# A change to a kernel

A Trainium2 kernel in raw Bass. Each change is traced through the code before it is run; then its result is given, and at the end why.

## The inputs

From the reference program:

~~~python
D_MODEL = 1024
BATCH = 1
SEQ = 256
DEPTH = 2
GRID_W = 64
CTX_LEN = 256
WIN_H = 8
WIN_W = 16
HD_A = 64
H_A = D_MODEL // 2 // HD_A
H_B = 4
DV_B = D_MODEL // 2 // H_B
DK_B = DV_B // 2
MLSTM_CHUNK = 64
HD_C = 128
H_C = D_MODEL // HD_C
KV_C = max(H_C // 4, 1)
Q_BLOCK = 128
ROPE_THETA = 10000.0
N_EXPERTS = 16
N_GROUPS = 4
EXP_PER_GROUP = N_EXPERTS // N_GROUPS
TOP_K = 2
D_FF_EXPERT = D_MODEL // 2
N_EVEN = (DEPTH + 1) // 2
N_ODD = DEPTH // 2
D_MIX = H_A * HD_A + H_B * DV_B
SIZES_EVEN = (H_A * HD_A, H_A * HD_A, H_A * HD_A,
              H_B * DK_B, H_B * DK_B, H_B * DV_B, H_B * DV_B, 4 * H_B)
D_IN_EVEN = sum(SIZES_EVEN)
SIZES_ODD = (H_C * HD_C, KV_C * HD_C, KV_C * HD_C)
D_IN_ODD = sum(SIZES_ODD)
EPS = 1e-6
NEG_BIG = -1e30
N_HEADS = 8
HEAD_DIM = 128
N_KV_HEADS = 2
ROPE_FRACTION_DIV = 4
ROPE_THETA_2 = 500000.0
IDX_HEADS = 8
IDX_DIM = 64
TOPK_MAX = 256
CONF_WIDTH = D_MODEL
CONF_KERNEL = 31
SC_WIDTH = D_MODEL
SC_KERNEL = 3
FFN_DIM = 2816
def setup_inputs(seed=0):
    out = dict(first_inputs(seed))
    for name, value in second_inputs(seed + 1).items():
        if name != "x":
            out[name + "_2"] = value
    return out
def setup_inputs(seed=0):
    import zlib
    import numpy as np
    out = dict(_drawn_inputs(seed))
    spreads = {}
    factors = {'na_q_norm_g': 8.0,
     'na_k_norm_g': 7.615,
     'na_rpb': 8.0,
     'gqa_q_norm_g': 5.25,
     'gqa_k_norm_g': 5.199,
     'q_norm_g_2': 5.98,
     'k_norm_g_2': 5.862,
     'conf_conv_b_2': 4.98,
     'conf_ln_b_2': 8.0,
     'ffn_conv_b_2': 4.958}
    for name, (base, spread) in spreads.items():
        noise = np.random.default_rng([zlib.crc32(name.encode()), seed]).standard_normal(out[name].shape)
        drawn = base * np.exp(spread * noise) if base else spread * noise
        out[name] = __import__('jax').numpy.asarray(drawn.astype(out[name].dtype))
    for name, factor in factors.items():
        out[name] = (out[name] * factor).astype(out[name].dtype)
    return out
~~~

## The kernel

This version passes the check below. Parts that the changes do not touch are left out, as marked.

~~~python
from contextlib import ExitStack
import numpy as np
import concourse.bass as bass
from concourse import mybir
F32 = mybir.dt.float32
BF16 = mybir.dt.bfloat16
ALU = mybir.AluOpType
ACT = mybir.ActivationFunctionType
AX = mybir.AxisListType.X
P = 128
D = 1024
KT = D // P
RING = 3
COLS = 512
EPS = 1e-6
BIG = 1e30
S_LAT = 256
S_CTX = 256
LT = S_LAT // P
CT = S_CTX // P
GRID_W = 64
ROWS = S_LAT // GRID_W
H_A, HD_A = 8, 64
H_B, DK_B, DV_B = 4, 64, 128
# ... lines 25 to 29 left out
N_EXP, N_GROUPS, EPG = 16, 4, 4
# ... lines 31 to 33 left out
CONF_K, SC_K = 31, 3
IDX_H, IDX_D = 8, 64
TOPK = 64
WIDTHS = [[128] * 4 + [96] * 5 + [64] * 7, [96] * 4 + [64] * 12]
FIXED = 3
# ... lines 39 to 44 left out
        self.sem = sem
        self.n = 0
def build(nc, A, out):
    ctx = ExitStack()
    serial = [0]
    def sb(stack, name, shape, dt=F32):
        serial[0] += 1
        return stack.enter_context(nc.sbuf_tensor(name, shape, dt))
    def signal(name):
        return Signal(ctx.enter_context(nc.semaphore(name)))
    bank = [ctx.enter_context(nc.psum_tensor(f"bank{i}", [P, COLS], F32)) for i in range(8)]
    ring = [sb(ctx, f"ring{i}", [P, KT * COLS]) for i in range(RING)]
    x = sb(ctx, "x", [P, 4, D])
    hT = sb(ctx, "hT", [P, KT, 512])
    ident = sb(ctx, "ident", [P, P])
    ones = sb(ctx, "ones", [P, P])
# ... lines 61 to 64 left out
    stage_done = signal("stage_done")
# ... lines 66 to 80 left out
    chunks = [0]
    block = ctx.enter_context(nc.Block())
# ... lines 83 to 90 left out
            def _(eng):
                if before:
                    eng.wait_ge(stage_done.sem, before)
                fn(eng)
                eng.drain()
                eng.sem_inc(stage_done.sem, 1)
# ... lines 97 to 104 left out
        def end(self):
            stage_done.n += self.members
    def chunk(n):
        return ring[n % RING]
    def stream(parts):
        n0 = chunks[0]
# ... lines 111 to 129 left out
    used_at = {}
# ... lines 131 to 152 left out
        for dst, src in pairs:
            eng.dma_start(dst, src).then_inc(sig.sem, 16)
            sig.n += 16
    st = Stage()
    @st.scalar
    def _(act):
        load(act, cond_landed, [(cond[:, :, :], A["cond"]), (fold[:, :], A["fold"])])
        load(act, x_landed, [(x[:, CT:CT + LT, :], A["x"][0].rearrange("(m p) d -> p m d", p=P)),
                             (x[:, 0:CT, :], A["ctx"][0].rearrange("(m p) d -> p m d", p=P))])
        load(act, mod_params_landed,
             [(gcols[:, :, 0, :], A["norm_mix_cols"].rearrange("l p k -> p l k")),
              (gcols[:, :, 1, :], A["norm_ffn_cols"].rearrange("l p k -> p l k")),
              (bcols[:, :, :], A["ada_b_cols"].rearrange("l p k -> p l k"))])
    @st.gpsimd
    def _(pool):
        pool.memset(silu_c[:, :, :], 0.0)
        pool.memset(ident[:, :], 0.0)
        pool.memset(ones[:, :], 1.0)
        pool.memset(eps_col[:, :], EPS)
        pool.drain()
        pool.affine_select(out=ident[:, :], in_=ident[:, :], compare_op=ALU.not_equal, fill=1.0,
                           base=0, pattern=[[-1, P]], channel_multiplier=1)
# ... lines 175 to 262 left out
            def _(sp):
                load(sp, params_landed,
                     [(router_w[:, :, :], A["router_w_wide"].rearrange("p (k n) -> p k n", k=KT)),
                      (router_b[:, :], A["router_b"].unsqueeze(0).to_broadcast([P, N_EXP])),
                      (na_gain[:, 0:1], A["na_q_gain"]), (na_gain[:, 1:2], A["na_k_gain"]), (na_window[:, :], A["window"]),
                      (ml_gb[:, :], A["mlstm_gate_b"].to_broadcast([P, 16])),
                      (g_gain[:, 0, :], A["gqa_q_norm_g"].to_broadcast([P, HD_C])),
                      (g_gain[:, 1, :], A["gqa_k_norm_g"].to_broadcast([P, HD_C])),
                      (g_rope[:, :, :, :], A["rope_grid"])])
# ... lines 272 to 341 left out
        nt = len(tiles)
# ... lines 343 to 351 left out
            def _(pe):
                for i in range(nt):
                    pe.wait_ge(rows_scaled.sem, r0 + i + 1)
                    for k in range(KT):
                        mm = pe.transpose(bank[2 * i + k // 4][:, (k % 4) * P:(k % 4 + 1) * P], xn[:, i, k * P:(k + 1) * P],
                                          ident[:, :])
                        if k % 4 == 3:
                            mm.then_inc(bank_full.sem, 1)
# ... lines 360 to 389 left out
    def moe(l, tiles, gateb, extra, extra_free):
        widths = WIDTHS[l]
        first_row = [sum(widths[:e]) for e in range(N_EXP)]
        nt = len(tiles)
        n_tok = nt * P
        h_rows = nc.dram_tensor(f"moe_h{l}", (n_tok, D), F32, kind="Internal").ap()
        y_rows = nc.dram_tensor(f"moe_y{l}", (sum(widths), D), F32, kind="Internal").ap()
        SA, SB = 64, 32
        def sem(name):
            return ctx.enter_context(nc.semaphore(f"{name}{l}"))
        with ExitStack() as mem:
# ... lines 401 to 416 left out
            h_stored = sem("h_stored")
# ... lines 418 to 434 left out
            def halves(j):
                b = buffers[j % N_BUF]
                which = order[j][0]
                return [b[:, h * 2048:(h + 1) * 2048].rearrange("p (k n) -> p k n", k=4 if which == "up" else 2)
                        for h in range(2)]
            def load_weights(sp, j, at):
                which, e, half = order[j]
                for h, dst in enumerate(halves(j)):
                    src = ((w1, w3)[h] if which == "up" else w2)[at].rearrange("o (t p) n -> p (o t) n", p=P)
                    src = src[:, 4 * half:4 * half + 4, :] if which == "up" else src[:, 2 * h:2 * h + 2, :]
                    sp.dma_start(dst, src).then_inc(w_landed[j % N_BUF], 16)
            @block.sync
            def _(sp):
                sp.wait_ge(stage_done.sem, extra_free)
                for j in range(N_BUF):
                    if j >= len(extra):
                        used, value = used_at[n0 + j - len(extra) - RING]
                        sp.wait_ge(used.sem, value)
                    load_weights(sp, j, slice(order[j][1], order[j][1] + 1))
# ... lines 454 to 464 left out
            picks_ready, idx_made, idx_ready = sem("picks_ready"), sem("idx_made"), sem("idx_ready")
            experts_ready = sem("experts_ready")
            hs_landed = [sem("hs_landed_even"), sem("hs_landed_odd")]
            hs_turned, hg_ready = sem("hs_turned"), sem("hg_ready")
            up_done, down_done = sem("up_done"), sem("down_done")
            wide_kept, rest_kept = sem("wide_kept"), sem("rest_kept")
            hidden_turned, silu_done, hidT_ready = sem("hidden_turned"), sem("silu_done"), sem("hidT_ready")
            ye_ready, dest_ready = sem("ye_ready"), sem("dest_ready")
# ... lines 473 to 485 left out
            def n_passes(eng):
                return eng.value_load(passes[0:1, 0:1], min_val=1, max_val=n_tok // SA)
# ... lines 488 to 499 left out
                    def freed(j):
                        which_was, e_was, half_was = order[(j - N_BUF) % n_w]
                        back = 0 if j >= N_BUF else 1
                        if which_was == "up":
                            sp.wait_ge(up_done, p * 32 + (2 * e_was + half_was + 4 - 32 * back))
                        else:
                            sp.wait_ge(down_done, p * parts[N_EXP] + (parts[e_was + 1] + 4 - parts[N_EXP] * back))
# ... lines 507 to 515 left out
            def _(pe):
                def landed(p, j):
                    pe.wait_ge(w_landed[j % N_BUF], p * (n_w // N_BUF * 32) + (j // N_BUF + 1) * 32)
                def rows_landed(p, e):
                    pe.wait_ge(hs_landed[e % 2], p * 128 + (e // 2 + 1) * 16)
# ... lines 521 to 565 left out
                def down(p, e):
# ... lines 567 to 610 left out
            def _(pool):
                pool.wait_ge(h_stored, 16 * nt)
                with pool.Fori(0, n_passes(pool)) as p:
                    pool.wait_ge(idx_ready, p + 1)
                    for e in range(N_EXP):
                        S = widths[e]
# ... lines 617 to 634 left out
            def _(act):
                def finish(p, e):
# ... lines 637 to 656 left out
                with act.Fori(0, n_passes(act)) as p:
                    for e in range(N_EXP + 1):
                        if e:
                            act.wait_ge(hidden_turned, p * N_EXP + (e + 1))
                            last = act.activation(sgT[:, 0:4 * SA].rearrange("p (k s) -> p k s", k=4),
                                                  bank[4][:, :].rearrange("p (k w s) -> p w k s", k=4, w=2)[:, 0],
                                                  ACT.Silu)
                            if rest[e - 1] == SA:
                                last = act.activation(sgT[:, 4 * SA:].rearrange("p (k s) -> p k s", k=4),
                                                      bank[5][:, :].rearrange("p (k w s) -> p w k s", k=4, w=2)[:, 0],
                                                      ACT.Silu)
                            elif rest[e - 1] == SB:
                                last = act.activation(
# ... lines 670 to 672 left out
                            last.then_inc(silu_done, 1)
                        if e < N_EXP:
                            act.wait_ge(up_done, p * 32 + (2 * e + 5))
                            act.wait_ge(hidden_turned, p * N_EXP + (e + 1))
                            act.activation(upped[:, 0:COLS], bank[2][:, :], ACT.Copy).then_inc(wide_kept, 1)
# ... lines 678 to 688 left out
            def _(dve):
                def take_rows(p, e):
                    dve.wait_ge(up_done, p * 32 + (2 * e + 1))
                    for half in range(2):
                        dve.wait_ge(hs_turned, p * 32 + (2 * e + half + 5))
                        dve.tensor_copy(hg[:, e % 2, 4 * half:4 * half + 4, 0:widths[e]],
                                        bank[half][:, 0:4 * widths[e]].rearrange("p (k s) -> p k s", k=4))\
                            .then_inc(hg_ready, 1)
                def take_rest(p, e):
                    dve.wait_ge(up_done, p * 32 + (2 * e + 5))
                    dve.wait_ge(hidden_turned, p * N_EXP + (e + 1))
                    dve.tensor_copy(upped[:, COLS:COLS + 8 * rest[e]], bank[3][:, 0:8 * rest[e]]).then_inc(rest_kept, 1)
                def multiply(p, e):
                    dve.wait_ge(silu_done, p * N_EXP + (e + 1))
                    dve.wait_ge(down_done, p * parts[N_EXP] + (parts[e] + 4))
                    last = dve.tensor_tensor(hidA[:, :, :], sgT[:, 0:4 * SA].rearrange("p (k s) -> p k s", k=4),
                                             bank[4][:, :].rearrange("p (k w s) -> p w k s", k=4, w=2)[:, 1], ALU.mult)
                    if rest[e] == SA:
                        last = dve.tensor_tensor(hidB[:, :].rearrange("p (k s) -> p k s", k=4),
                                                 sgT[:, 4 * SA:].rearrange("p (k s) -> p k s", k=4),
                                                 bank[5][:, :].rearrange("p (k w s) -> p w k s", k=4, w=2)[:, 1], ALU.mult)
                    elif rest[e] == SB:
                        last = dve.tensor_tensor(
# ... lines 712 to 714 left out
                    last.then_inc(hidT_ready, 1)
                def spread(table, n):
# ... lines 717 to 721 left out
                with dve.Fori(0, n_passes(dve)) as p:
# ... lines 723 to 726 left out
                    ins.then_inc(picks_ready, 1)
                    dve.wait_ge(idx_made, p + 1)
                    dve.tensor_copy(idx[:, :], bank[7][:, 0:N_EXP]).then_inc(idx_ready, 1)
# ... lines 730 to 735 left out
                    dve.tensor_reduce(expert[:, :], whose[:, :, :], AX, ALU.max).then_inc(experts_ready, 1)
                    spread(tables[:, 0, :], first)
                    spread(tables[:, 1, :], width)
                    dve.tensor_scalar(held[:, 0, :, :], rank[:, :, :], 0.0, None, ALU.is_ge)
                    dve.tensor_tensor(held[:, 1, :, :], rank[:, :, :], width[:, :, :], ALU.is_lt)
                    dve.tensor_scalar(wgt_now[:, :, :], width[:, :, :], -1.0, None, ALU.add)
                    dve.drain()
                    dve.tensor_tensor(wgt_now[:, :, :], rank[:, :, :], wgt_now[:, :, :], ALU.min)
# ... lines 744 to 749 left out
                    dve.tensor_tensor(wgt_now[:, :, :], wgt[:, :, :], held[:, 0, :, :], ALU.mult)
                    dve.tensor_tensor(rank[:, :, :], rank[:, :, :], width[:, :, :], ALU.subtract)
                    dve.drain()
                    take_rows(p, 0)
                    for e in range(N_EXP):
                        if e:
                            multiply(p, e - 1)
                        if e < N_EXP - 1:
                            take_rows(p, e + 1)
                        if rest[e]:
                            take_rest(p, e)
                    multiply(p, N_EXP - 1)
                    for i, m in enumerate(tiles):
                        dve.wait_ge(yg_landed[i], p * 32 + 32)
                        dve.wait_ge(yg_scaled, p * nt + (i + 1))
                        dve.scalar_tensor_tensor(yg(i, 0), yg(i, 1), wgt_now[:, i, 1:2], yg(i, 0),
                                                 ALU.mult, ALU.add)
                        dve.drain()
                        dve.tensor_tensor(yg(i, 0), yg(i, 0), gateb[:, 1, int(m < CT), :], ALU.mult)
                        dve.drain()
                        dve.tensor_tensor(x[:, m, :], yg(i, 0), x[:, m, :], ALU.add).then_inc(yg_added, 1)
            st.end()
            ring_free.n += 1
# ... lines 773 to 778 stand in the diff
        r0, g0 = route_made.n, route_picked.n
        n_tok = nt * P
        part = sb(mem, f"r_part{l}", [P, n_tok])
        warm = sb(mem, f"r_warm{l}", [P, 1])
        sc = sb(mem, f"r_sc{l}", [P, nt, N_EXP])
        sel = sb(mem, f"r_sel{l}", [P, nt, N_EXP])
        pair = sb(mem, f"r_pair{l}", [P, nt * N_GROUPS, 6])
        gs = sb(mem, f"r_gs{l}", [P, nt * N_GROUPS])
        best = sb(mem, f"r_best{l}", [P, nt])
        hots = sb(mem, f"r_hots{l}", [P, 2, nt, N_EXP])
        hot, hot2 = hots[:, 0], hots[:, 1]
        tie = sb(mem, f"r_tie{l}", [P, N_EXP])
        fuller = sb(mem, f"r_fuller{l}", [P, N_EXP, N_EXP])
        at = sb(mem, f"r_at{l}", [P, 2, nt])
        inverse = sb(mem, f"r_inverse{l}", [P, 3, N_EXP])
        prio = sb(mem, f"r_prio{l}", [P, N_EXP])
        before = sb(mem, f"r_before{l}", [P, P])
# ... lines 796 to 800 left out
        st = Stage()
        @st.gpsimd
        def _(pool):
            pool.iota(prio[:, :], pattern=[[-1, N_EXP]], base=N_EXP, channel_multiplier=0,
                      allow_small_or_imprecise_dtypes=True)
            pool.iota(iota[:, :], pattern=[[1, P]], base=0, channel_multiplier=0,
                      allow_small_or_imprecise_dtypes=True)
            pool.iota(tie[:, :], pattern=[[-1, N_EXP]], base=N_EXP, channel_multiplier=0,
                      allow_small_or_imprecise_dtypes=True)
            for w in dict.fromkeys(widths):
                a, n = widths.index(w), widths.count(w)
                pool.iota(tables[:, 0, a:a + n], pattern=[[w, n]], base=sum(widths[:a]), channel_multiplier=0,
                          allow_small_or_imprecise_dtypes=True)
# ... lines 814 to 817 left out
            pool.iota(token[:, :], pattern=[[P, nt]], base=0, channel_multiplier=1,
                      allow_small_or_imprecise_dtypes=True)
            pool.affine_select(out=before[:, :], in_=ones[:, :], compare_op=ALU.is_gt, fill=0.0,
                               base=0, pattern=[[1, P]], channel_multiplier=-1)
            pool.drain()
            pool.sem_inc(route_made.sem, 1)
        @st.tensor
        def _(pe):
# ... lines 826 to 847 left out
            pe.matmul(bank[7][:, 0:nt * N_EXP], ones[:, :], every, start=True, stop=True).then_inc(bank_full.sem, 1)
        @st.scalar
        def _(act):
            act.activation(warm[:, :], ones[:, 0:1], ACT.Sigmoid)
            act.wait_ge(bank_full.sem, f0 + LOGITS)
            act.activation(part[:, :], bank[0][:, 0:n_tok], ACT.Copy).then_inc(act_out.sem, 1)
# ... lines 854 to 856 left out
            for j in range(2 * nt):
# ... lines 858 to 860 left out
                if j % 2:
                    m = j // 2
                    act.wait_ge(bank_free_act.sem, b0 + j + 1)
                    act.dma_start(h_rows[m * P:(m + 1) * P, :], h_tok[:, m, :]).then_inc(h_stored, 16)
        @st.vector
        def _(dve):
# ... lines 867 to 891 left out
            hg = pair[:, :, 0].rearrange("p (m g) -> p m g", g=N_GROUPS)
# ... lines 893 to 971 left out
    def heads_and_attention(gates, early, wo_landed, extra):
        with ExitStack() as mem:
# ... lines 974 to 1004 left out
            def sig(name):
                return ctx.enter_context(nc.semaphore(f"e_{name}"))
# ... lines 1007 to 1056 left out
            def _(sp):
                sp.wait_ge(stage_done.sem, allocated)
                load(sp, bias_landed, loads)
# ... lines 1060 to 1067 left out
            def _(sp):
                sp.wait_ge(val_full, 8)
                sp.wait_ge(hm_ready, 1)
                load(sp, wo_landed, [(early[:, 0:KT * COLS].rearrange("p (k n) -> p k n", k=KT),
                                      rows(A["even_w_out"][0])[:, :, 0:COLS])])
# ... lines 1073 to 1083 left out
            DENSE, MAX, KEYS, VALS = bank[0:2], bank[2], bank[3:6], bank[6:8]
            S, T, O = bank[2:4], bank[4:6], bank[6]
# ... lines 1086 to 1420 left out
                def weigh(n, j):
                    h, r = runs[n]
                    q = 4 * n + j
                    cols = span(r, j)
                    dve.scalar_tensor_tensor(e_t[:, q % 2, cols], MAX[:, cols], colc[:, j, 0, r * 4 + h:r * 4 + h + 1],
                                             cap_of(r, j).rearrange("p b c -> p (b c)"), ALU.subtract, ALU.max)\
                        .then_inc(exp_in, 1)
# ... lines 1428 to 1602 left out
            def _(sp):
                sp.wait_ge(stage_done.sem, allocated)
                load(sp, wo_landed, [(wt[1], rows(A["even_w_out"][0])[:, :, COLS:2 * COLS])])
# ... lines 1606 to 1655 left out
    def odd_mixer(gates):
        with ExitStack() as mem:
# ... lines 1658 to 1670 left out
            def sig(name):
                return ctx.enter_context(nc.semaphore(f"g_{name}"))
# ... lines 1673 to 1698 left out
            DENSE, S, T, O = bank[0:2], bank[2:4], bank[4], bank[5]
# ... lines 1700 to 1969 left out
        before = stage_done.n
        def issue():
            @block.sync
            def _(sp):
                sp.wait_ge(stage_done.sem, before)
                load(sp, second_landed, loads)
        small["issue"] = issue
    def hybrid_layers(spare):
        PAD = 32
# ... lines 1979 to 1998 left out
        weighed = spare[:, 1, 0, :].rearrange("p (b n) -> p b n", b=2)
# ... lines 2000 to 2020 left out
        def sig(name):
            return ctx.enter_context(nc.semaphore(f"y_{name}"))
# ... lines 2023 to 2042 left out
        n0 = chunks[0]
# ... lines 2044 to 2057 left out
        parts = []
# ... lines 2059 to 2119 left out
        S, T, O = bank[4:6], bank[6], bank[7]
        st = Stage()
# ... lines 2122 to 2471 left out
        def _(dve):
# ... lines 2473 to 2536 left out
            def keep(l, s):
# ... lines 2538 to 2543 left out
                dst, pad = (glu, PAD) if kind == "a" else (cx, 2)
# ... lines 2545 to 2575 left out
            def tap(l, k):
# ... lines 2577 to 2579 left out
                for f in range(KT):
                    src = glu[:, f, PAD - (CONF_K - 1) + k:PAD - (CONF_K - 1) + k + S_LAT]
# ... lines 2582 to 2631 left out
            def merge(l, s):
# ... lines 2633 to 2636 left out
                for half in range(2):
                    f = 4 * c + 2 * half
                    b = bank[p + half][:, :].rearrange("p (f t) -> p f t", f=2)
                    dst = merged[:, f:f + 2, :] if kind == "at" else weighed[:, half, :].rearrange("p (f t) -> p f t", f=2)
# ... lines 2641 to 2649 left out
                else:
                    dve.sem_inc(freed_dve, 1)
            def up(l, c):
# ... lines 2653 to 2719 left out
        def _(pool):
# ... lines 2721 to 2723 left out
            pool.sem_inc(pads_zero, 1)
            for l in range(2):
                sw = small[l]["sw"]
                sem, value = freed_at(l, ("c", 3))
                pool.wait_ge(sem, value)
                sem, value = freed_at(l, ("cb", 1))
                pool.wait_ge(sem, value)
# ... lines 2731 to 2741 left out
                pool.sem_inc(short_done, 1)
        st.end()
        @block.sync
        def _(sp):
            for c in range(2):
                for i in range(LT):
                    sp.wait_ge(out_ready, or0 + 2 * c + i + 1)
                    sp.dma_start(out[0, i * P:(i + 1) * P, c * COLS:(c + 1) * COLS],
                                 x[:, CT + i, c * COLS:(c + 1) * COLS]).then_inc(out_landed, 16)
            sp.wait_ge(out_landed, ol0 + 64)
    def first_layer(l, gates, extra):
        extra_free = [stage_done.n]
        if l:
            modulated(modc[l], 0, list(range(4)))
            odd_mixer(gates)
        else:
# ... lines 2758 to 2764 stand in the diff
        begin()
        gates = [None, sb(ctx, "gateb1", [P, 2, 1, D])]
        with ExitStack() as mem:
            gates[0] = sb(mem, "gateb0", [P, 2, 2, D])
            first_layer(0, gates, chunk_buffers(mem, 0))
        load_second_block(ctx)
        with ExitStack() as mem:
            first_layer(1, gates, chunk_buffers(mem, 1))
        hybrid_layers(gates[1])
    program()
    ctx.close()
def constants():
# ... lines 2777 to 2795 left out
def layouts(i):
    a = {n: i[n] for n in ("x", "ctx", "ada_w", "ada_b", "even_w_in", "even_w_out", "na_rpb", "mlstm_gate_b",
                           "mlstm_norm_g", "odd_w_in", "odd_w_out", "gqa_q_norm_g", "gqa_k_norm_g",
                           "router_b", "exp_w1", "exp_w3", "exp_w2", "w_in_2", "q_norm_g_2", "k_norm_g_2",
                           "w_attn_out_2", "w_conf_out_2", "w_sc_out_2", "w_o_2", "w_up_2", "w_down_2")}
    def cols(v):
# ... lines 2802 to 2818 left out
def kernel(**inputs):
# ... lines 2820 to 2822 left out
    arrays, A = {}, {}
    for name, a in layouts({n: np.asarray(v) for n, v in inputs.items()}).items():
        arrays[f"in_{name}"] = a
        A[name] = nc.dram_tensor(f"in_{name}", a.shape, mybir.dt.from_np(a.dtype), kind="ExternalInput").ap()
# ... lines 2827 to 2830 left out
~~~

## The check

Each version is built for the chip and then run in the instruction-level simulator with its race detector on. The run must end, and the outputs must be finite and agree with the reference within bounds. A version can fail by a data race, a semaphore race, a deadlock, NaN or inf, wrong values, a read of memory that it has not written, or a refusal by the build. The simulator fills memory that was never written with NaN and refuses most reads of bytes that still belong to an earlier tile. The race detector takes semaphore waits and drains, with what follows from them, as order. Queue order serves between TensorE's matmuls and transposes, except in the row-tile case below; on another engine it does not order a compute instruction's write after an earlier compute instruction's read, whatever the distance. It also counts as data races, when nothing orders them, two engines on one PSUM bank and 32-partition quadrant, reads included; two matmuls from different row tiles of one tiling mode into one bank and quadrant; and two Pool instructions in which different Q7 cores both read or both write the same 16 partitions, the cores being counted from each operand's start partition. A wait on an engine's compute instruction covers its earlier compute instructions. Most reads of SBUF or PSUM bytes last written under another tensor's name are refused, padding included.

## Change 1, to the kernel above

~~~diff
--- before.py
+++ after.py
@@ -773,6 +773,406 @@
             chunks[0] += n_w
             for j in range(RING):
                 used_at[chunks[0] - RING + j] = (ring_free, 1)
+    def moe_summed(l, tiles, gateb, extra, extra_free):
+        widths = WIDTHS[l]
+        nt = len(tiles)
+        n_tok = nt * P
+        h_rows = nc.dram_tensor(f"moe_h{l}", (n_tok, D), F32, kind="Internal").ap()
+        SA, SB = 64, 32
+        def sem(name):
+            return ctx.enter_context(nc.semaphore(f"{name}{l}"))
+        with ExitStack() as mem:
+            rank = sb(mem, f"rank{l}", [P, nt, 2])
+            wgt = sb(mem, f"wgt{l}", [P, nt, 2])
+            width = sb(mem, f"width{l}", [P, nt, 2])
+            mine = sb(mem, f"mine{l}", [P, nt, 2, N_EXP])
+            placed = sb(mem, f"placed{l}", [P, nt * 2, N_EXP])
+            weighed = sb(mem, f"weighed{l}", [P, nt * 2, N_EXP])
+            place_of = sb(mem, f"place_of{l}", [P, N_EXP])
+            tables = sb(mem, f"tables{l}", [P, 2, N_EXP])
+            whose = sb(mem, f"whose{l}", [P, N_EXP, N_EXP])
+            expert = sb(mem, f"expert{l}", [P, N_EXP], mybir.dt.int32)
+            iota = sb(mem, f"iota{l}", [P, P])
+            passes = sb(mem, f"passes{l}", [P, 1], mybir.dt.int32)
+            h_stored = sem("h_stored")
+            h_tok = sb(mem, f"h_tok{l}", [P, nt, D])
+            n0 = chunks[0]
+            buffers = [b[:, :] for b in extra] + [chunk(n0 + r)[:, :] for r in range(RING)]
+            N_BUF = len(buffers)
+            w_landed = [sem(f"w_landed{r}_") for r in range(N_BUF)]
+            w1, w3, w2 = A["exp_w1"][l], A["exp_w3"][l], A["exp_w2"][l]
+            order = [("up", 0, 0), ("up", 0, 1)]
+            for e in range(1, N_EXP):
+                order += [("up", e, 0), ("up", e, 1), ("down", e - 1, 0)]
+            order.append(("down", N_EXP - 1, 0))
+            place = {what: j for j, what in enumerate(order)}
+            n_w = len(order)
+            def halves(j):
+                b = buffers[j % N_BUF]
+                which = order[j][0]
+                return [b[:, h * 2048:(h + 1) * 2048].rearrange("p (k n) -> p k n", k=4 if which == "up" else 2)
+                        for h in range(2)]
+            def load_weights(sp, j, at):
+                which, e, half = order[j]
+                for h, dst in enumerate(halves(j)):
+                    src = ((w1, w3)[h] if which == "up" else w2)[at].rearrange("o (t p) n -> p (o t) n", p=P)
+                    src = src[:, 4 * half:4 * half + 4, :] if which == "up" else src[:, 2 * h:2 * h + 2, :]
+                    sp.dma_start(dst, src).then_inc(w_landed[j % N_BUF], 16)
+            @block.sync
+            def _(sp):
+                sp.wait_ge(stage_done.sem, extra_free)
+                for j in range(N_BUF):
+                    if j >= len(extra):
+                        used, value = used_at[n0 + j - len(extra) - RING]
+                        sp.wait_ge(used.sem, value)
+                    load_weights(sp, j, slice(order[j][1], order[j][1] + 1))
+            route(l, mem, h_rows, h_stored, h_tok, rank, wgt, mine, placed, place_of, tables, iota, passes, nt, widths)
+            picks = sb(mem, f"picks{l}", [P, 2 * nt, P])
+            idx = sb(mem, f"idx{l}", [P, N_EXP], mybir.dt.int32)
+            step = sb(mem, f"step{l}", [P, N_EXP + 1])
+            hs = hT[:, 0:4, :].rearrange("p k t -> p (k t)").rearrange("p (b d) -> p b d", b=2)
+            hg = hT[:, 4:8, :].rearrange("p k t -> p (k t)").rearrange("p (b k s) -> p b k s", b=2, k=KT)
+            upped = sb(mem, f"upped{l}", [P, 2 * COLS])
+            sgT = sb(mem, f"sgT{l}", [P, 8 * SA])
+            hidA = sb(mem, f"hidA{l}", [P, 4, SA])
+            hidB = sb(mem, f"hidB{l}", [P, 4 * SA])
+            ye = sb(mem, f"ye{l}", [P, 2, 768])
+            lane = sb(mem, f"lane{l}", [P, 2, P])
+            lane_picks = sb(mem, f"lane_picks{l}", [P, 2, 2 * nt, P])
+            both = sb(mem, f"both{l}", [P, 2 * nt, 2, N_EXP])
+            slot_of = sb(mem, f"slot_of{l}", [P, 2, 2 * N_EXP])
+            token_no = sb(mem, f"token_no{l}", [P, n_tok])
+            spread = sb(mem, f"spread{l}", [P, 2, 2, n_tok])
+            gated = sb(mem, f"gated{l}", [P, 2, COLS])
+            picks_ready, idx_made, idx_ready = sem("picks_ready"), sem("idx_made"), sem("idx_ready")
+            experts_ready = sem("experts_ready")
+            hs_landed = [sem("hs_landed_even"), sem("hs_landed_odd")]
+            hs_turned, hg_ready = sem("hs_turned"), sem("hg_ready")
+            up_done, down_done = sem("up_done"), sem("down_done")
+            wide_kept, rest_kept = sem("wide_kept"), sem("rest_kept")
+            hidden_turned, silu_done, hidT_ready = sem("hidden_turned"), sem("silu_done"), sem("hidT_ready")
+            ye_ready, lanes_ready, slots_made, spread_ready = [sem(n) for n in (
+                "ye_ready", "lanes_ready", "slots_made", "spread_ready")]
+            summed, added, lane_made = sem("summed"), sem("added"), sem("lane_made")
+            ahead = {hs_turned: 4, hg_ready: 2, wide_kept: 1, rest_kept: 1, hidden_turned: 1, hidT_ready: 1,
+                     ye_ready: 2, up_done: 3, down_done: 4, summed: 4, added: 2}
+            routed = stage_done.n
+            rest = [w - SA for w in widths]
+            rests = [sum(r > 0 for r in rest[:e]) for e in range(N_EXP + 1)]
+            parts = [e + rests[e] for e in range(N_EXP + 1)]
+            def n_passes(eng):
+                return eng.value_load(passes[0:1, 0:1], min_val=1, max_val=n_tok // SA)
+            @block.sync
+            def _(sp):
+                sp.wait_ge(stage_done.sem, routed)
+                for s, n in ahead.items():
+                    sp.sem_inc(s, n)
+                sp.wait_ge(experts_ready, 1)
+                at = [slice(e, e + 1) for e in range(FIXED)]
+                at += [bass.ds(sp.value_load(expert[0:1, e:e + 1], min_val=0, max_val=N_EXP - 1), 1)
+                       for e in range(FIXED, N_EXP)]
+                with sp.Fori(0, n_passes(sp)) as p:
+                    def freed(j):
+                        which_was, e_was, half_was = order[(j - N_BUF) % n_w]
+                        back = 0 if j >= N_BUF else 1
+                        if which_was == "up":
+                            sp.wait_ge(up_done, p * 32 + (2 * e_was + half_was + 4 - 32 * back))
+                        else:
+                            sp.wait_ge(down_done, p * parts[N_EXP] + (parts[e_was + 1] + 4 - parts[N_EXP] * back))
+                    with sp.If_ne(sp.to_reg(p), 0):
+                        for j in range(N_BUF):
+                            freed(j)
+                            load_weights(sp, j, at[order[j][1]])
+                    for j in range(N_BUF, n_w):
+                        freed(j)
+                        load_weights(sp, j, at[order[j][1]])
+            st = Stage()
+            @st.tensor
+            def _(pe):
+                def landed(p, j):
+                    pe.wait_ge(w_landed[j % N_BUF], p * (n_w // N_BUF * 32) + (j // N_BUF + 1) * 32)
+                def rows_landed(p, e):
+                    pe.wait_ge(hs_landed[e % 2], p * 128 + (e // 2 + 1) * 16)
+                def turn_rows(p, e):
+                    S = widths[e]
+                    pe.wait_ge(added, p * 2 * N_EXP + max(2 * e - 4, 2))
+                    for half in range(2):
+                        if e == 0:
+                            pe.wait_ge(hg_ready, p * 32 + (half + 1))
+                        for k in range(4):
+                            kk = 4 * half + k
+                            mm = pe.transpose(bank[half][:, k * S:(k + 1) * S], hs[0:S, e % 2, kk * P:(kk + 1) * P],
+                                              ident[0:S, 0:S])
+                        mm.then_inc(hs_turned, 1)
+                def up(p, e, half):
+                    j = place["up", e, half]
+                    if half == 0:
+                        pe.wait_ge(hg_ready, p * 32 + (2 * e + 4))
+                        pe.wait_ge(wide_kept, p * N_EXP + (e + 1))
+                        pe.wait_ge(rest_kept, p * rests[N_EXP] + (rests[e] + 1))
+                    landed(p, j)
+                    w = halves(j)
+                    for k in range(4):
+                        kk = 4 * half + k
+                        for a in range(2):
+                            mm = pe.matmul(bank[2][SA * a:SA * a + SA, :], hg[:, e % 2, kk, 0:SA], w[a][:, k, :],
+                                           start=(kk == 0), stop=(kk == KT - 1))
+                    for k in range(4):
+                        kk = 4 * half + k
+                        if rest[e] == SA:
+                            for a in range(2):
+                                mm = pe.matmul(bank[3][SA * a:SA * a + SA, :], hg[:, e % 2, kk, SA:2 * SA], w[a][:, k, :],
+                                               start=(kk == 0), stop=(kk == KT - 1))
+                        elif rest[e] == SB:
+                            for q in range(4):
+                                mm = pe.matmul(bank[3][SB * q:SB * q + SB, 0:256], hg[:, e % 2, kk, SA:SA + SB],
+                                               w[q // 2][:, k, 256 * (q % 2):256 * (q % 2) + 256],
+                                               start=(kk == 0), stop=(kk == KT - 1))
+                    mm.then_inc(up_done, 1)
+                def turn_hidden(p, e):
+                    pe.wait_ge(wide_kept, p * N_EXP + (e + 2))
+                    pe.wait_ge(rest_kept, p * rests[N_EXP] + (rests[e + 1] + 1))
+                    pe.wait_ge(hidT_ready, p * N_EXP + (e + 1))
+                    for k in range(4):
+                        mm = pe.transpose(bank[4][:, k * P:(k + 1) * P], upped[:, k * P:(k + 1) * P], ident[:, :])
+                    for j in range(rest[e] // 16):
+                        mm = pe.transpose(bank[5][:, j * P:(j + 1) * P], upped[:, COLS + j * P:COLS + (j + 1) * P],
+                                          ident[:, :])
+                    mm.then_inc(hidden_turned, 1)
+                def down(p, e):
+                    j = place["down", e, 0]
+                    pe.wait_ge(hidT_ready, p * N_EXP + (e + 2))
+                    landed(p, j)
+                    w = halves(j)
+                    pe.wait_ge(ye_ready, p * parts[N_EXP] + (parts[e] + 2))
+                    for k in range(4):
+                        for a in range(2):
+                            mm = pe.matmul(bank[6][SA * a:SA * a + SA, :], hidA[:, k, :],
+                                           w[k // 2][:, k % 2, COLS * a:COLS * a + COLS], start=(k == 0), stop=(k == 3))
+                    mm.then_inc(down_done, 1)
+                    for k in range(4):
+                        if rest[e] == SA:
+                            for a in range(2):
+                                mm = pe.matmul(bank[7][SA * a:SA * a + SA, :], hidB[:, k * SA:(k + 1) * SA],
+                                               w[k // 2][:, k % 2, COLS * a:COLS * a + COLS],
+                                               start=(k == 0), stop=(k == 3))
+                        elif rest[e] == SB:
+                            for q in range(4):
+                                mm = pe.matmul(bank[7][SB * q:SB * q + SB, 0:256], hidB[:, k * SB:(k + 1) * SB],
+                                               w[k // 2][:, k % 2, 256 * q:256 * q + 256], start=(k == 0), stop=(k == 3))
+                    if rest[e]:
+                        mm.then_inc(down_done, 1)
+                def sum_up(p, e, i):
+                    if i == 0:
+                        pe.wait_ge(spread_ready, p * N_EXP + (e + 1))
+                        pe.wait_ge(ye_ready, p * parts[N_EXP] + (parts[e + 1] + 2))
+                    pe.wait_ge(hg_ready, p * 32 + (2 * min(e + 3, N_EXP - 1) + 4))
+                    pe.wait_ge(added, p * 2 * N_EXP + (2 * e + i + 2))
+                    t = slice(i * P, (i + 1) * P)
+                    for a in range(2):
+                        mm = pe.matmul(bank[a][:, :], spread[SA * a:SA * a + SA, e % 2, 0, t],
+                                       ye[SA * a:SA * a + SA, e % 2, 0:COLS], start=True, stop=(rest[e] == 0))
+                    if rest[e]:
+                        for q in range(4):
+                            mm = pe.matmul(bank[q // 2][:, 256 * (q % 2):256 * (q % 2) + 256],
+                                           spread[SB * q:SB * q + SB, e % 2, 1, t], ye[SB * q:SB * q + SB, e % 2, COLS:],
+                                           start=False, stop=(q % 2 == 1))
+                    mm.then_inc(summed, 1)
+                with pe.Fori(0, n_passes(pe)) as p:
+                    pe.wait_ge(picks_ready, p + 1)
+                    for i in range(2 * nt):
+                        mm = pe.matmul(bank[7][:, 0:N_EXP], picks[:, i, :], mine[:, i // 2, i % 2, :],
+                                       start=(i == 0), stop=(i == 2 * nt - 1))
+                    mm.then_inc(idx_made, 1)
+                    pe.wait_ge(lanes_ready, p + 1)
+                    for b in range(2):
+                        for i in range(2 * nt):
+                            mm = pe.matmul(bank[6][:, 32 * b:32 * b + 32], lane_picks[:, b, i, :],
+                                           both[:, i, :, :].rearrange("p a e -> p (a e)"), start=(i == 0),
+                                           stop=(i == 2 * nt - 1))
+                    mm.then_inc(slots_made, 1)
+                    rows_landed(p, 0)
+                    turn_rows(p, 0)
+                    for e in range(N_EXP):
+                        up(p, e, 0)
+                        if e < N_EXP - 1:
+                            rows_landed(p, e + 1)
+                        if e:
+                            turn_hidden(p, e - 1)
+                        if e < N_EXP - 1:
+                            turn_rows(p, e + 1)
+                        up(p, e, 1)
+                        if e >= 2:
+                            sum_up(p, e - 2, 0)
+                        if e:
+                            down(p, e - 1)
+                        if e >= 2:
+                            sum_up(p, e - 2, 1)
+                    turn_hidden(p, N_EXP - 1)
+                    sum_up(p, N_EXP - 2, 0)
+                    down(p, N_EXP - 1)
+                    sum_up(p, N_EXP - 2, 1)
+                    for i in range(nt):
+                        sum_up(p, N_EXP - 1, i)
+            @st.gpsimd
+            def _(pool):
+                for a in range(2):
+                    pool.iota(lane[:, 0, SA * a:SA * a + SA], pattern=[[1, SA]], base=0, channel_multiplier=0,
+                              allow_small_or_imprecise_dtypes=True)
+                for q in range(4):
+                    pool.iota(lane[:, 1, SB * q:SB * q + SB], pattern=[[1, SB]], base=SA, channel_multiplier=0,
+                              allow_small_or_imprecise_dtypes=True)
+                pool.iota(token_no[:, :], pattern=[[1, n_tok]], base=0, channel_multiplier=0,
+                          allow_small_or_imprecise_dtypes=True)
+                pool.drain()
+                pool.sem_inc(lane_made, 1)
+                pool.wait_ge(h_stored, 16 * nt)
+                with pool.Fori(0, n_passes(pool)) as p:
+                    pool.wait_ge(idx_ready, p + 1)
+                    for e in range(N_EXP):
+                        S = widths[e]
+                        pool.wait_ge(hs_turned, p * 32 + (2 * e + 2))
+                        pool.tensor_tensor(step[:, e:e + 1], ones[:, 0:1], ones[:, 0:1], ALU.mult)
+                        pool.indirect_dma_start(hs[0:S, e % 2, :], None, h_rows[:, :],
+                                                bass.IndirectOffsetOnAxis(idx[0:S, e:e + 1], 0))\
+                            .then_inc(hs_landed[e % 2], 16)
+                    pool.drain()
+            @st.scalar
+            def _(act):
+                def finish(p, e):
+                    act.wait_ge(summed, p * 2 * N_EXP + (2 * e + 2))
+                    act.wait_ge(down_done, p * parts[N_EXP] + (parts[e] + 5))
+                    act.activation(ye[:, e % 2, 0:COLS], bank[6][:, :], ACT.Copy).then_inc(ye_ready, 1)
+                    if rest[e]:
+                        act.wait_ge(down_done, p * parts[N_EXP] + (parts[e] + 6))
+                        act.activation(ye[:, e % 2, COLS:COLS + 8 * rest[e]], bank[7][:, 0:8 * rest[e]], ACT.Copy)\
+                            .then_inc(ye_ready, 1)
+                with act.Fori(0, n_passes(act)) as p:
+                    for e in range(N_EXP + 1):
+                        if e:
+                            act.wait_ge(hidden_turned, p * N_EXP + (e + 1))
+                            last = act.activation(sgT[:, 0:4 * SA].rearrange("p (k s) -> p k s", k=4),
+                                                  bank[4][:, :].rearrange("p (k w s) -> p w k s", k=4, w=2)[:, 0],
+                                                  ACT.Silu)
+                            if rest[e - 1] == SA:
+                                last = act.activation(sgT[:, 4 * SA:].rearrange("p (k s) -> p k s", k=4),
+                                                      bank[5][:, :].rearrange("p (k w s) -> p w k s", k=4, w=2)[:, 0],
+                                                      ACT.Silu)
+                            elif rest[e - 1] == SB:
+                                last = act.activation(
+                                    sgT[:, 4 * SA:4 * SA + 4 * SB].rearrange("p (j h s) -> p j h s", j=2, h=2),
+                                    bank[5][:, 0:256].rearrange("p (j w h s) -> p w j h s", j=2, w=2, h=2)[:, 0],
+                                    ACT.Silu)
+                            last.then_inc(silu_done, 1)
+                        if e < N_EXP:
+                            act.wait_ge(up_done, p * 32 + (2 * e + 5))
+                            act.wait_ge(hidden_turned, p * N_EXP + (e + 1))
+                            act.activation(upped[:, 0:COLS], bank[2][:, :], ACT.Copy).then_inc(wide_kept, 1)
+                        if e:
+                            finish(p, e - 1)
+            @st.vector
+            def _(dve):
+                def take_rows(p, e):
+                    dve.wait_ge(up_done, p * 32 + (2 * e + 1))
+                    for half in range(2):
+                        dve.wait_ge(hs_turned, p * 32 + (2 * e + half + 5))
+                        dve.tensor_copy(hg[:, e % 2, 4 * half:4 * half + 4, 0:widths[e]],
+                                        bank[half][:, 0:4 * widths[e]].rearrange("p (k s) -> p k s", k=4))\
+                            .then_inc(hg_ready, 1)
+                def take_rest(p, e):
+                    dve.wait_ge(up_done, p * 32 + (2 * e + 5))
+                    dve.wait_ge(hidden_turned, p * N_EXP + (e + 1))
+                    dve.tensor_copy(upped[:, COLS:COLS + 8 * rest[e]], bank[3][:, 0:8 * rest[e]]).then_inc(rest_kept, 1)
+                def multiply(p, e):
+                    dve.wait_ge(silu_done, p * N_EXP + (e + 1))
+                    dve.wait_ge(down_done, p * parts[N_EXP] + (parts[e] + 4))
+                    last = dve.tensor_tensor(hidA[:, :, :], sgT[:, 0:4 * SA].rearrange("p (k s) -> p k s", k=4),
+                                             bank[4][:, :].rearrange("p (k w s) -> p w k s", k=4, w=2)[:, 1], ALU.mult)
+                    if rest[e] == SA:
+                        last = dve.tensor_tensor(hidB[:, :].rearrange("p (k s) -> p k s", k=4),
+                                                 sgT[:, 4 * SA:].rearrange("p (k s) -> p k s", k=4),
+                                                 bank[5][:, :].rearrange("p (k w s) -> p w k s", k=4, w=2)[:, 1], ALU.mult)
+                    elif rest[e] == SB:
+                        last = dve.tensor_tensor(
+                            hidB[:, 0:4 * SB].rearrange("p (h j s) -> p j h s", h=2, j=2),
+                            sgT[:, 4 * SA:4 * SA + 4 * SB].rearrange("p (j h s) -> p j h s", j=2, h=2),
+                            bank[5][:, 0:256].rearrange("p (j w h s) -> p w j h s", j=2, w=2, h=2)[:, 1], ALU.mult)
+                    last.then_inc(hidT_ready, 1)
+                def weigh(p, e):
+                    dve.wait_ge(summed, p * 2 * N_EXP + (2 * e + 2))
+                    for b in range(1 + (rest[e] > 0)):
+                        ins = dve.tensor_scalar(spread[:, e % 2, b, :], token_no[:, :], slot_of[:, b, e:e + 1],
+                                                slot_of[:, b, N_EXP + e:N_EXP + e + 1], ALU.is_equal, ALU.mult)
+                    ins.then_inc(spread_ready, 1)
+                def add_sums(p, e, i):
+                    dve.wait_ge(summed, p * 2 * N_EXP + (2 * e + i + 5))
+                    m = tiles[i]
+                    for a in range(2):
+                        cols = slice(a * COLS, (a + 1) * COLS)
+                        ins = dve.tensor_tensor(gated[:, a, :], bank[a][:, :], gateb[:, 1, int(m < CT), cols], ALU.mult)
+                    ins.then_inc(added, 1)
+                    dve.drain()
+                    for a in range(2):
+                        cols = slice(a * COLS, (a + 1) * COLS)
+                        dve.tensor_tensor(x[:, m, cols], gated[:, a, :], x[:, m, cols], ALU.add)
+                    dve.drain()
+                with dve.Fori(0, n_passes(dve)) as p:
+                    dve.drain()
+                    for i in range(2 * nt):
+                        ins = dve.tensor_scalar(picks[:, i, :], iota[:, :], rank[:, i // 2, i % 2:i % 2 + 1],
+                                                None, ALU.is_equal)
+                    ins.then_inc(picks_ready, 1)
+                    dve.wait_ge(idx_made, p + 1)
+                    dve.tensor_copy(idx[:, :], bank[7][:, 0:N_EXP]).then_inc(idx_ready, 1)
+                    dve.tensor_tensor(whose[:, :, :], place_of[:, :].unsqueeze(1).to_broadcast([P, N_EXP, N_EXP]),
+                                      iota[:, 0:N_EXP].unsqueeze(2).to_broadcast([P, N_EXP, N_EXP]), ALU.is_equal)
+                    dve.drain()
+                    dve.tensor_tensor(whose[:, :, :], whose[:, :, :],
+                                      iota[:, 0:N_EXP].unsqueeze(1).to_broadcast([P, N_EXP, N_EXP]), ALU.mult)
+                    dve.drain()
+                    dve.tensor_reduce(expert[:, :], whose[:, :, :], AX, ALU.max).then_inc(experts_ready, 1)
+                    dve.wait_ge(lane_made, 1)
+                    for b in range(2):
+                        for i in range(2 * nt):
+                            dve.tensor_scalar(lane_picks[:, b, i, :], lane[:, b, :], rank[:, i // 2, i % 2:i % 2 + 1], None,
+                                              ALU.is_equal)
+                    dve.tensor_copy(both[:, :, 0, :], mine[:, :, :, :].rearrange("p m c e -> p (m c) e"))
+                    dve.tensor_tensor(both[:, :, 1, :], placed[:, :, :],
+                                      wgt[:, :, :].rearrange("p m c -> p (m c)").unsqueeze(2)
+                                      .to_broadcast([P, 2 * nt, N_EXP]), ALU.mult).then_inc(lanes_ready, 1)
+                    dve.tensor_tensor(weighed[:, :, :], placed[:, :, :],
+                                      tables[:, 1, :].unsqueeze(1).to_broadcast([P, 2 * nt, N_EXP]), ALU.mult)
+                    dve.drain()
+                    dve.tensor_reduce(width[:, :, :].rearrange("p m c -> p (m c)"), weighed[:, :, :], AX, ALU.add)
+                    dve.drain()
+                    dve.tensor_tensor(rank[:, :, :], rank[:, :, :], width[:, :, :], ALU.subtract)
+                    dve.drain()
+                    dve.wait_ge(slots_made, p + 1)
+                    dve.tensor_copy(slot_of[:, :, :], bank[6][:, 0:64].rearrange("p (b e) -> p b e", b=2))
+                    dve.drain()
+                    take_rows(p, 0)
+                    for e in range(N_EXP):
+                        if e:
+                            multiply(p, e - 1)
+                        if e < N_EXP - 1:
+                            take_rows(p, e + 1)
+                        if rest[e]:
+                            take_rest(p, e)
+                        if e:
+                            weigh(p, e - 1)
+                        if e >= 2:
+                            add_sums(p, e - 2, 0)
+                            add_sums(p, e - 2, 1)
+                    multiply(p, N_EXP - 1)
+                    add_sums(p, N_EXP - 2, 0)
+                    add_sums(p, N_EXP - 2, 1)
+                    weigh(p, N_EXP - 1)
+                    for i in range(nt):
+                        add_sums(p, N_EXP - 1, i)
+            st.end()
+            chunks[0] += n_w
+            for j in range(RING):
+                used_at[chunks[0] - RING + j] = (stage_done, stage_done.n)
     MAX_PASSES = 8
     def route(l, mem, h_rows, h_stored, h_tok, rank, wgt, mine, placed, place_of, tables, iota, passes, nt, widths):
         f0, a0, b0 = bank_full.n, act_out.n, bank_free_act.n
@@ -2758,7 +3158,7 @@
             even_mixer(gates, extra, extra_free)
         tiles = list(range(4)) if l == 0 else [2, 3]
         modulated(modc[l], 1, tiles)
-        moe(l, tiles, gates[l], extra, extra_free[0])
+        (moe, moe_summed)[l](l, tiles, gates[l], extra, extra_free[0])
     def chunk_buffers(mem, l):
         return [sb(mem, f"extra{l}_{i}", [P, KT * COLS]) for i in range(EXTRA)]
     def program():
~~~

### Trace

1. Hunks in order.
 - Hunk 1 adds `moe_summed`: the SBUF tiles `lane`, `lane_picks`, `both`, `slot_of`, `token_no`, `spread`, `gated` and `ye`, and the semaphores `lanes_ready`, `slots_made`, `spread_ready`, `summed`, `added`, `lane_made`.
 - PE gets a slot-table matmul into bank 6 and `sum_up` into banks 0 and 1. Act gets a new `finish`. DVE gets `weigh` and `add_sums`. Pool gets three kinds of iota. At the end `used_at` points at `stage_done`.
 - Hunk 2 makes layer 1 call `moe_summed`, layer 0 still `moe`.

2. Numbers for layer 1. `tiles=[2,3]`, so nt=2 and n_tok=256. `widths=[96]*4+[64]*12`, so `rest` is 32 for e=0..3 and 0 afterwards. `rests[16]=4`, `parts[16]=20`, n_w = 2+45+1 = 48. The value of `EXTRA` is left out, so `n_w // N_BUF` cannot be checked.

3. Slot table. `lane_picks[:, b, i, :]` is token by lane, and `both` is token by 32. The output is [128, 32] in bank 6 at columns 0:32 and 32:64. Group b=1 starts after group b=0 has finished, so clearing the bits of the bank loses no sum. Lane rows hold 0..63 twice and 64..95 four times. `lane` is written by two plus four Pool iotas over all 128 columns, then `pool.drain()` and `lane_made`; DVE waits `lane_made` >= 1. The bank 6 copy follows `slots_made`, and `down(0)` waits `hidT_ready`, which DVE raises later, after the drain. Unfilled slots get weight 0, provided `placed` holds one-hot rows; its writer is left out.

4. Do `turn_rows` and `sum_up` collide on banks 0 and 1? `added` starts at 2, and `add_sums(x,i)` brings it to 2x+i+3. `turn_rows(E)` follows `sum_up(E-4,1)`, whose add gives 2E-4. For E=4 the wait is max(4,2)=4, and for E=15 it is 26. The line `pe.wait_ge(added, p * 2 * N_EXP + max(2 * e - 4, 2))` covers it, and at the next pass E=0 asks for 32p+2, all of the earlier adds.

5. Does `sum_up` overwrite rows that DVE still reads? In loop e the last transposes are for e+1. `sum_up(e-2)` waits `hg_ready` >= 2(e+1)+4, and `take_rows(e+1)` brings the count to 2+2(e+2)=2e+6. These are equal. At the tail `min(...,15)` gives 34, the full count. This pair is ordered.

6. Between token tiles, `sum_up(x,0)` waits 2x+2, which is `add_sums(x-1,1)`. `sum_up(x,1)` waits 2x+3, which is `add_sums(x,0)`. The increment rides on the second `gated` instruction, and a wait on an engine's compute instruction covers its earlier compute instructions, so both bank reads are done.

7. Reuse of `ye` and `spread`. `summed` starts at 4, so `sum_up(x,1)` gives 2x+6. `finish(e)` and `weigh(e)` wait 2e+2, that is x=e-2, the last reader of the same parity. `sum_up(e)` waits `ye_ready` >= parts[e+1]+2, covering both copies, and `spread_ready` >= e+1. `add_sums` waits 2e+i+5, the matching count. The scalar operands in `weigh` are [128,1] columns, legal for DVE.

8. Could this cycle? In PE loop e, `sum_up(e-2,0)` needs `weigh(e-2)` and `finish(e-2)` from loop e-1, and `take_rows(e+1)`, whose transposes are issued earlier in the same loop. `sum_up(e-2,1)` needs `add_sums(e-2,0)`, which DVE reaches after `take_rest(e)` (`up(e,1)` already issued) and `weigh(e-1)` (needs `summed` of e-3). At the tail `add_sums(14,·)` follows `multiply(15)`, which `turn_hidden(15)` feeds. No cycle appears.

9. Inside `sum_up`, which part of the array does each matmul use? For a=0 the operands are `spread[0:64,...]` and `ye[0:64,...]` into bank 0. For a=1 they are partitions 64:128 into bank 1. These are two 64-row tiles, each with its own bank, so they do not meet.

10. For e=0..3 `if rest[e]:` is true and four more follow: `pe.matmul(bank[q // 2][:, 256 * (q % 2):256 * (q % 2) + 256], spread[SB * q:SB * q + SB, ...], ye[SB * q:SB * q + SB, e % 2, COLS:], ...)`.
 - q=0: SBUF partitions 0:32, bank 0, columns 0:256, output partitions 0:128.
 - q=1: SBUF partitions 32:64, bank 0, columns 256:512, output partitions 0:128.
 - q=2: partitions 64:96, bank 1, columns 0:256.
 - q=3: partitions 96:128, bank 1, columns 256:512.

 The contraction rows select the row tile, so q=0 and q=1 are different row tiles of the same 32-row mode. Both write all four quadrants of bank 0. The pair q=2, q=3 does the same in bank 1.

11. Do disjoint columns save it? The Trainium skill's PSUM page says different row tiles may not access the same bank at the same time and software must order them; it measured errors for two such writes in one bank and quadrant, and a different address in that bank still collides. Is there a wait between q=0 and q=1? The loop body holds only `pe.matmul`, and the only increment is `mm.then_inc(summed, 1)` after q=3. Queue order does not serve across row tiles of one tiling mode in one bank and quadrant, and the TensorE page describes such tiles starting about 4 ns apart. The suspicion stands. It occurs on the first `sum_up(0,0)`.

12. Are the other small matmuls of the same kind? `up` and `down` use `bank[3][SB * q:SB * q + SB, 0:256]` with contraction over all 128 partitions. Those are column tiles in separate quadrants, which may share a bank. Only `sum_up` puts different row tiles in one bank and quadrant.

13. Accumulation over the start matmul: `start=True` wrote all 512 columns, so `start=False` adds in each half. The arithmetic is right if ordered. The q=0 matmul has stop False over columns 0:256; `last_mm` has no effect on the chip, so this is secondary.

14. Space: `spread` 4 KiB, `lane_picks` 4 KiB, `gated` 4 KiB, `ye` 6 KiB and small ones per partition. The total of the stack cannot be formed from what is printed.

15. Weighing. Waits and counts for the new semaphores agree, and values look right. The unordered q=0/q=1 writes to bank 0 are present on every schedule from expert 0 of layer 1, and the same for q=2/q=3 in bank 1. The forecast is a data race report on a PSUM bank between two TensorE row tiles; a build refusal for unseen reasons is the lesser possibility.

Verdict before the run: it fails with a data race (chance of passing: 5 in 100).

### Result

The version failed with a data race.

~~~text
PsumBankConflict: PSUM bank conflict (core 0): PE WRITE(bank0) and the earlier PE WRITE(bank0) both use PSUM bank 0, partitions 0-31, and nothing orders them: the earlier instruction is PE instruction #2711 and engine PE is only synchronized with PE instructions through #2684. PSUM collision: two Tensor Engine matmuls from different row tiles (stationary operands at SBUF partitions 0 and 32, tiling mode 32x128) write the same PSUM bank quadrant (partitions 0-127 and 0-127) without ordering. The PE array runs different row tiles of one tiling mode concurrently; on trn2 this is NRT error 1004 (PSUM_COLLISION) at 4 or more fp32 columns per matmul and silently wrong sums at 1-2 columns.
Prior Instruction I-8297 :  PE Matmult out=[dt.float32@bank0_set:[[512, 128], [1, 256]]] in=[dt.float32@ye1_set+512:[[1536, 32], [1, 256]], dt.float32@spread1_set+256:[[1024, 32], [1, 128]]] start_tensor_calc=False stop_tensor_calc=False tile_size=(32, 128) tile_position=(0, 0) 
Current Instruction I-8298 :  PE Matmult out=[dt.float32@bank0_set+256:[[512, 128], [1, 256]]] in=[dt.float32@ye1_set+49664:[[1536, 32], [1, 256]], dt.float32@spread1_set+33024:[[1024, 32], [1, 128]]] start_tensor_calc=False stop_tensor_calc=True tile_size=(32, 128) tile_position=(32, 0) 
~~~

## Trying a fix

Steps 10 and 11 found it. I-8297 is q=0 at tile_position (0, 0), I-8298 q=1 at (32, 0), both 32x128 tiles writing bank0 on partitions 0-127. PE's order reaches only #2684, short of #2711. Bank 1 needs the same order for q=2 and q=3.

~~~diff
--- before.py
+++ after.py
@@ -974,5 +974,7 @@
                                        ye[SA * a:SA * a + SA, e % 2, 0:COLS], start=True, stop=(rest[e] == 0))
                     if rest[e]:
-                        for q in range(4):
+                        for q in (0, 2, 1, 3):
+                            if q == 1:
+                                pe.drain()
                             mm = pe.matmul(bank[q // 2][:, 256 * (q % 2):256 * (q % 2) + 256],
                                            spread[SB * q:SB * q + SB, e % 2, 1, t], ye[SB * q:SB * q + SB, e % 2, COLS:],
~~~

Tiles q=0 and q=2 use separate banks; the drain completes both before q=1 and q=3 reuse those banks. The last matmul is still q=3, so `summed` keeps its counts, and the drain waits on no other engine. The risks are a detector that wants a semaphore on PE, an objection to the stop flags, or a later fault never reached. A pass is the likelier outcome. Chance of passing: 72 in 100.

The patched version passed the check.

The run confirms the order between q=0 and q=1 in the simulator; the patched version was not run on a chip. It cures the fault: the drain holds q=1 and q=3 until every earlier PE instruction has finished. That gives up overlap with earlier PE work at this point, for two token tiles of each expert with a rest. q=2 and q=3 get the same order, and the check reports no other place.

## Why change 1 failed

The deciding rule is in the check, in the message and in the Trainium skill's PSUM page: different row tiles of one tiling mode may not write one bank and quadrant at once. Before the change, `moe` added the expert rows on DVE, from `yg(i, 0)` and `yg(i, 1)`, so these matmuls did not exist. A chip would be harmed: they write 256 fp32 columns, where the skill reports error 1004.

The trace in hindsight. The forecast before the first run was right; steps 10 and 11 decided it. Step 12 is false in two places. In `down` these column tiles go to `bank[7]`; only those of `up` go to `bank[3]`. The other false sentence is "Only `sum_up` puts different row tiles in one bank and quadrant". `turn_rows` with S=64 transposes from row 0 into bank 1, where `sum_up` with a=1 writes from row 64; the `added` wait that step 4 recounted orders the transposes after the earlier sums, and the `hg_ready` wait of step 5 orders the sums after the transposes. The message does not name the q=2/q=3 pair; it follows from the same lines. Step 13's `stop` False also stands in the patched version, which settles it for the check. Step 2 left `EXTRA`, step 3 the writer of `placed`, and step 14 the space total open; the patched version, which keeps them, failed on none in the simulator.

To carry over. When a change packs small-contraction matmuls by slicing operands at different start partitions, list each one's row tile, bank and output quadrants; two row tiles of one tiling mode in one bank and quadrant need a completion wait or a drain between them, whatever their columns.
